# A change to a kernel

A Trainium2 kernel in Tile. Each change is traced through the code before it is run; then its result is given, and at the end why.

## The inputs

From the reference program:

~~~python
D_MODEL = 1024
BATCH = 1
SEQ = 512
DEPTH = 1
DEC_BATCH = 1
DEC_SEQ = 256
PAST_LEN = 128
N_META = 16
NORM_EPS = 1e-6
SSM_WIDTH = D_MODEL // 2
SSM_GROUP = 16
SSM_GROUPS = SSM_WIDTH // SSM_GROUP
SSM_STATE = 64
SSM_DT_MIN = 1e-3
SSM_DT_MAX = 1e-1
RET_HEADS = 4
RET_QK_DIM = 128
RET_V_DIM = 2 * RET_QK_DIM
RET_QK_WIDTH = RET_HEADS * RET_QK_DIM
RET_V_WIDTH = RET_HEADS * RET_V_DIM
RET_CHUNK = 128
ROPE_BASE = 10000.0
D_FF = ((-(-8 * D_MODEL // 3) + 255) // 256) * 256
IN_SPLITS = (SSM_WIDTH, RET_QK_WIDTH, RET_QK_WIDTH, RET_V_WIDTH, RET_V_WIDTH, D_MODEL, D_MODEL)
IN_WIDTH = sum(IN_SPLITS)
IN_SPLIT_POINTS = tuple(sum(IN_SPLITS[:i + 1]) for i in range(len(IN_SPLITS) - 1))
kernel_name = "hybrid_s5_retention_encoder"
_drawn_inputs = setup_inputs
def setup_inputs(seed: int = 0) -> dict:
    key = jax.random.key(seed)
    ks = jax.random.split(key, 24)
    f32 = jnp.float32
    def normal(k, shape):
        return jax.random.normal(k, shape, f32)
    def dense(k, fan_in, fan_out):
        return normal(k, (DEPTH, fan_in, fan_out)) * fan_in ** -0.5
    def gain(k, shape):
        return 1.0 + 0.02 * normal(k, shape)
    ssm_shape = (DEPTH, 2, SSM_GROUPS, SSM_STATE)
    b_shape = (DEPTH, 2, SSM_GROUPS, SSM_STATE, SSM_GROUP)
    c_shape = (DEPTH, 2, SSM_GROUPS, SSM_GROUP, SSM_STATE)
    n_idx = jnp.arange(SSM_STATE, dtype=f32)
    heads = jnp.arange(RET_HEADS, dtype=f32)
    decay_init = jnp.log(2.0 ** (5.0 + heads) - 1.0)
    return {
        "x_prompt": normal(ks[0], (BATCH, SEQ, D_MODEL)),
        "x_sample": normal(ks[1], (DEC_BATCH, DEC_SEQ, D_MODEL)),
        "meta_tokens": 0.5 * normal(ks[2], (N_META, D_MODEL)),
        "norm_mix_g": gain(ks[3], (DEPTH, D_MODEL)),
        "w_in": dense(ks[4], D_MODEL, IN_WIDTH),
        "ssm_lam_re": -0.5 + 0.01 * normal(ks[5], ssm_shape),
        "ssm_lam_im": jnp.pi * n_idx + 0.01 * normal(ks[6], ssm_shape),
        "ssm_log_step": jax.random.uniform(ks[7], (DEPTH, 2, SSM_GROUPS), f32,
                                           math.log(SSM_DT_MIN), math.log(SSM_DT_MAX)),
        "ssm_b_re": normal(ks[8], b_shape) * (2 * SSM_GROUP) ** -0.5,
        "ssm_b_im": normal(ks[9], b_shape) * (2 * SSM_GROUP) ** -0.5,
        "ssm_c_re": 0.5 * normal(ks[10], c_shape),
        "ssm_c_im": 0.5 * normal(ks[11], c_shape),
        "ssm_d": normal(ks[12], (DEPTH, SSM_WIDTH)),
        "w_ssm_glu": dense(ks[13], SSM_WIDTH, 2 * D_MODEL),
        "ret_decay_logit": decay_init + 0.01 * normal(ks[14], (DEPTH, 2, RET_HEADS)),
        "w_ret_out": dense(ks[15], RET_V_WIDTH, D_MODEL),
        "w_out": dense(ks[16], D_MODEL, D_MODEL),
        "norm_ffn_g": gain(ks[17], (DEPTH, D_MODEL)),
        "w_ffn_in": dense(ks[18], D_MODEL, 2 * D_FF),
        "w_ffn_out": dense(ks[19], D_FF, D_MODEL),
        "norm_final_g": gain(ks[20], (D_MODEL,)),
    }
def setup_inputs(seed=0):
    import zlib
    import numpy as np
    out = dict(_drawn_inputs(seed))
    spreads = {}
    factors = {'norm_mix_g': 3.965, 'ssm_lam_re': 8.0, 'norm_ffn_g': 4.087, 'norm_final_g': 2.958}
    for name, (base, spread) in spreads.items():
        noise = np.random.default_rng([zlib.crc32(name.encode()), seed]).standard_normal(out[name].shape)
        drawn = base * np.exp(spread * noise) if base else spread * noise
        out[name] = jnp.asarray(drawn.astype(out[name].dtype))
    for name, factor in factors.items():
        out[name] = (out[name] * factor).astype(out[name].dtype)
    return out
~~~

## The kernel

This version passes the check below. Parts that the changes do not touch are left out, as marked.

~~~python
import math
from collections import deque
import concourse.bass as bass
import concourse.tile as tile
from concourse import mybir
from concourse.masks import make_identity
F32 = mybir.dt.float32
F32R = mybir.dt.float32r
I32 = mybir.dt.int32
AF = mybir.ActivationFunctionType
ALU = mybir.AluOpType
PSUM = bass.MemoryType.PSUM
DRAM = bass.MemoryType.DRAM
D = 1024
NM = 16
SP = 512
SS = 256
NT = SP + SS
NA = NT + NM
KT = D // 128
H = 4
DV = 256
G = 32
DFF = 2816
KF = DFF // 128
EPS = 1e-6
MAGIC = 12582912.0
QSCALE = 128 ** -0.5
SPILL = 10
WR = 3
WH = 6
EARLY = (1, 2)
AH = 6
# ... lines 34 to 46 stand in the diff
    A = nc.scalar
    P = nc.gpsimd
    T = nc.tensor
    def pool(name, bufs=1, side=None, space=None):
        kw = {}
        if space is not None:
            kw["space"] = space
        if side is not None:
            kw["side"] = side
        if space is not DRAM:
            kw["reuse_waits"] = "tile"
        return tc.tile_pool(name=name, bufs=bufs, **kw)
    def raw(t):
        return t.bitcast(F32)
    def mm3(out, l, r, start, stop):
        T.matmul(out, l[0], r[0], start=start, stop=False)
        T.matmul(out, l[0], r[1], start=False, stop=False)
        T.matmul(out, l[1], r[0], start=False, stop=stop)
    def mm(out, l, r, start=True, stop=True):
        T.matmul(out, l, r, start=start, stop=stop)
    def tt(e, out, a, b, op):
        e.tensor_tensor(out=out, in0=a, in1=b, op=op)
    def ts(e, out, a, s1, op0, s2=None, op1=None):
        if op1 is None:
            e.tensor_scalar(out=out, in0=a, scalar1=s1, scalar2=None, op0=op0)
        else:
            e.tensor_scalar(out=out, in0=a, scalar1=s1, scalar2=s2, op0=op0, op1=op1)
    def stt(out, a, s, b, op0, op1):
        V.scalar_tensor_tensor(out=out, in0=a, scalar=s, in1=b, op0=op0, op1=op1)
    def act(out, a, f, **kw):
        A.activation(out=out, in_=a, func=f, **kw)
    MUL, ADD, SUB = ALU.mult, ALU.add, ALU.subtract
    ctx = []
    def enter(cm):
        p = cm.__enter__()
        ctx.append(cm)
# ... lines 83 to 91 left out
    kqscr = dr.tile([2 * H, 128, NA], F32, name="kqscr")
    vscr = dr.tile([H, 128, 6, DV], F32, name="vscr")
    vmscr = dr.tile([H, NM, DV], F32, name="vmscr")
    zscr = dr.tile([H, 128, 6, DV], F32, name="zscr")
    tabscr = dr.tile([H, 128, 6, 256], F32, name="tabscr")
    gascr = dr.tile([KT, 128, NT], F32, name="gascr")
    gbscr = dr.tile([KT, 128, NT], F32, name="gbscr")
# ... lines 99 to 113 left out
    wk = enter(pool("wk"))
    def load(src, p=None):
        if p is None:
            r = wk.tile([128, 1024], F32, name="wraw", tag="wraw", bufs=WR)
# ... lines 118 to 121 left out
    def convert(x, eng=V, p=wk, bufs=WH, tag="w"):
# ... lines 123 to 125 left out
        tt(eng, lo, x, raw(hi), SUB)
        return hi, lo
    def whole(src, **kw):
        box = []
        def first():
            box.append(load(src))
            return convert(box[0][:, 0:512], **kw)
        return [first, lambda: convert(box[0][:, 512:1024], **kw)]
    class Ops:
        def __init__(self, src, ahead):
            self.src, self.q, self.ahead = src, deque(), ahead
        def fill(self, n):
            while len(self.q) < n:
                f = next(self.src, None)
                if f is None:
                    return
                self.q.append(f())
        def next(self):
            self.fill(1)
            w = self.q.popleft()
            self.fill(self.ahead)
            return w
        def two(self):
            return [self.next(), self.next()]
    srcs = [I["win"][i] for i in range(44)] + [I["wro"][0], I["wro"][1]]
    for m in range(KT):
        srcs += ([I["wro"][m + 2]] if m + 2 < KT else []) + [I["wglu"][m]]
    raws = {}
    def fetch(*js):
        for j in js:
            if j < len(srcs) and j not in raws:
                raws[j] = load(srcs[j])
    def plain(j):
        def first():
            fetch(j, j + 1, j + 2)
# ... lines 161 to 169 left out
    def pair_unit(i):
# ... lines 171 to 174 left out
        def p1():
            fetch(j, j + 1, j + 2)
# ... lines 177 to 180 left out
        def p2():
            a11, a12, a21, a22 = pieces()
            tt(P, a11, a21, a11, SUB)
            return convert(a12)
        def p6():
            a11, a12, a21, a22 = pieces()
            w = convert(a11)
            tt(P, a12, a12, a11, SUB)
            tt(P, a11, a22, a11, SUB)
            return w
        def p4():
            w = convert(pieces()[3])
            fetch(j + 3)
            return w
        def p5():
            w = convert(pieces()[2])
            fetch(j + 4)
# ... lines 198 to 200 left out
    def wsl(w, off, n):
        return [x[:, off % 512:off % 512 + n] for x in w[off // 512]]
# ... lines 203 to 233 left out
    n1 = [n1p.tile([128, KT, NA], F32R, name=f"n1{s}") for s in ("hi", "lo")]
# ... lines 235 to 251 left out
    def tmp(n=G, dt=F32):
        nb[0] += 1
        return tp[-1].tile([128, n], dt, name=f"pt{nb[0]}", tag="pt", bufs=44 if tp[-1] is x0 else 12)
    def pexp(x, n):
# ... lines 256 to 263 left out
        stt(r, kf, -0.693359375, x, MUL, ADD)
        yield
        stt(r, kf, 2.12194440e-4, r, MUL, ADD)
# ... lines 267 to 269 left out
        for c in (1.0 / 720, 1.0 / 120, 1.0 / 24, 1.0 / 6, 0.5, 1.0):
            stt(p, p, c, r, ADD, MUL)
# ... lines 272 to 274 left out
        stt(x, p, 1.0, sc.bitcast(F32), ADD, MUL)
        yield
    def together(*gens):
        gens = list(gens)
        while gens:
            for g in list(gens):
                if next(g, gens) is gens:
# ... lines 282 to 289 left out
    def s5_params():
# ... lines 291 to 293 left out
        V.tensor_copy(out=dt, in_=prm[:, 2, :])
# ... lines 295 to 303 left out
        def angle():
# ... lines 305 to 308 left out
            yield from chain(
# ... lines 310 to 312 left out
                lambda: stt(r, kf, -c1, th, MUL, ADD),
                lambda: stt(r, kf, -c2, r, MUL, ADD),
                lambda: stt(r, kf, -c3, r, MUL, ADD),
# ... lines 316 to 318 left out
            def sine():
                ts(V, sn, zz, 1.0 / 362880, MUL)
                yield
                for c in (-1.0 / 5040, 1.0 / 120, -1.0 / 6):
                    stt(sn, sn, c, zz, ADD, MUL)
                    yield
                stt(sn, sn, 1.0, r, ADD, MUL)
                yield
            def cosine():
                ts(V, cs, zz, -1.0 / 3628800, MUL)
                yield
                for c in (1.0 / 40320, -1.0 / 720, 1.0 / 24, -0.5):
                    stt(cs, cs, c, zz, ADD, MUL)
# ... lines 332 to 335 left out
            for _ in range(2):
                s2, c2t = tmp(), tmp()
                yield from chain(
                    lambda: tt(V, c2t, sn, sn, MUL),
                    lambda: stt(s2, sn, 2.0, cs, MUL, MUL),
# ... lines 341 to 355 left out
        def powers():
            for st, n in ((1, 1), (2, 2), (4, 4)):
                ts_ = [x0.tile([128, 4, G], F32, name="pq", tag="pq", bufs=4)[:, :n] for _ in range(4)]
                ar = pw[:, 0, st:st + 1, :].to_broadcast([128, n, G])
                ai_ = pw[:, 1, st:st + 1, :].to_broadcast([128, n, G])
# ... lines 361 to 364 left out
                tt(V, pw[:, 0, st + 1:st + 1 + n, :], ts_[0], ts_[1], SUB)
                yield
                tt(V, pw[:, 1, st + 1:st + 1 + n, :], ts_[2], ts_[3], ADD)
                yield
        bts = [x0.tile([128, G, 16], F32, name="bt", tag="bt", bufs=2) for _ in range(2)]
        def inputs():
            t1, t2, t3, t4, cr, ci, nr = (tmp() for _ in range(7))
            ai = pw[:, 1, 1, :]
            yield from chain(
# ... lines 374 to 379 left out
                lambda: tt(V, t3, t3, t4, SUB),
# ... lines 381 to 387 left out
            tt(P, Bb[:, 0], Bb[:, 0], bts[0], SUB)
# ... lines 389 to 411 left out
    tp.append(x0)
    gmix = x0.tile([128, D], F32, name="gmix")
    braw = x0.tile([128, 2, G, 16], F32, name="braw")
    xts = [x0.tile([128, D], F32, name="xt", tag="xt", bufs=7) for _ in range(7)]
    nxs = [x0.tile([128, D], F32, name="nx", tag="nx", bufs=7) for _ in range(7)]
    rows = [128] * 6 + [NM]
    def load_x(i):
        src = I["meta"]
        if i < 6:
            src = I["xp"][128 * i:128 * i + 128] if i < 4 else I["xs"][128 * (i - 4):128 * (i - 4) + 128]
# ... lines 422 to 425 left out
    nc.sync.dma_start(out=prm, in_=I["s5p"])
    load_x(1)
    nc.sync.dma_start(out=gmix, in_=I["gmix"].to_broadcast([128, D]))
    load_x(2)
    fetch(0)
    load_x(3)
    fetch(1)
# ... lines 433 to 435 left out
    nc.sync.dma_start(out=braw, in_=I["s5b"])
    nc.sync.dma_start(out=Cc, in_=I["s5c"])
    nc.sync.dma_start(out=dcol[32:48], in_=I["s5d"])
    nc.sync.dma_start(out=eye[32:48], in_=I["eye"])
# ... lines 440 to 448 left out
    def scale_row(i):
        n = rows[i]
        stt(nxs[i][:n], xts[i][:n], rs[i][:, 0:1], gmix[:n], MUL, MUL)
    def n1_part(i, hf):
        return [x[:, hf * 4:hf * 4 + 4, 128 * i:128 * i + rows[i]] for x in n1]
    halves = {}
    def to_features(i):
        n = rows[i]
        halves[i] = []
        for hf in range(2):
# ... lines 459 to 462 left out
            halves[i].append(ps[:, :4 * n].rearrange("p (j c) -> p j c", j=4))
    def n1_hi(i):
        for hf, ps in enumerate(halves[i]):
            act(n1_part(i, hf)[0], ps, AF.Copy)
    def n1_lo(i):
        for hf, ps in enumerate(halves[i]):
            hi, lo = n1_part(i, hf)
            tt(V, lo, ps, raw(hi), SUB)
    def proj_block(ps, w, c0, width, kt=KT, act_src=n1, wofs=0, by_pass=False):
        if by_pass:
            for n, (i, j) in enumerate(((0, 0), (1, 0), (0, 1))):
                for k in range(kt):
                    mm(ps[:, :width], wsl(w, wofs + k * 128, 128)[i], act_src[j][:, k, c0:c0 + width],
                       n == 0 and k == 0, n == 2 and k == kt - 1)
            return
        for k in range(kt):
            mm3(ps[:, :width], wsl(w, wofs + k * 128, 128), [x[:, k, c0:c0 + width] for x in act_src],
                k == 0, k == kt - 1)
    def banks(ps):
        return [ps[:, 0], ps[:, 1]]
    def proj_fm(ps, w, meta=0, **kw):
        for b in range(2):
            proj_block(ps[:, b], w, 384 * b, 384 + meta * b, **kw)
    ups, uws = {}, {}
    def u_block(m, b):
        if b == 0:
            ups[m] = [single(), single()] if m == 2 else banks(pair())
        proj_block(ups[m][b], uws[m], 384 * b, 384 + NM * b, by_pass=m == 0 and b == 0)
# ... lines 491 to 502 left out
    def step(n):
        for _ in range(n):
            next(params, None)
# ... lines 506 to 555 left out
    BK = 4
    NB = G // BK
    def bank(b, pwt, t0, Bm, neg):
# ... lines 559 to 575 left out
        tt(P, er, er, tm, ADD if neg else SUB)
        tt(e2, ei, pr, bi, MUL)
        tt(e2, tn, pi, br, MUL)
        tt(e2, ei, ei, tn, SUB if neg else ADD)
        return er9, ei9
    def e_lane():
        def transposed(e):
            et = s5.tile([128, 2, BK, 128], F32, name="et", tag="et", bufs=2)
            for ri in range(2):
                ps = single()
                for g in range(BK):
                    T.transpose(ps[:, g * 128:(g + 1) * 128],
                                e[ri][:, g, 1:9].rearrange("p t h -> p (t h)"), ident)
                act(et[:, ri].rearrange("p g c -> p (g c)"), ps, AF.Copy)
            return et
        es = {0: bank(0, pwE, 0, Bb, False)}
        ets = {}
        yield
        es[1] = bank(1, pwE, 0, Bb, False)
        ets[0] = transposed(es[0])
        V.memset(X[64:128, :, :, 0:2], 0.0)
        V.memset(X[64:128, :, :, 66:67], 0.0)
        yield
        for b in range(NB):
            if b + 2 < NB:
# ... lines 601 to 606 stand in the diff
                psv = ps[:, :396].rearrange("p (g r c) -> p r g c", g=2, r=2)
                for gg in range(2):
                    g = g2 * 2 + gg
                    for ri in range(2):
                        mm(psv[:, ri, gg], et[:, ri, g, :], Vt[:, b * BK + g, :])
                gs = slice(b * BK + g2 * 2, b * BK + g2 * 2 + 2)
                act(X[0:64, :, gs, :], psv[0:64], AF.Copy)
                act(X[64:128, :, gs, 2:66], psv[64:128, :, :, 65:1:-1], AF.Copy)
                V.tensor_copy(out=X[64:128, :, gs, 67:99], in_=psv[64:128, :, :, 98:66:-1])
            if b == NB - 3:
                late_params()
            yield
    def scan_lane():
        Xf = X.rearrange("p r g c -> p (r g) c")
        A8f = A8.rearrange("p k r g -> p k (r g)")
        def step(dst, src, nseq, parts):
            pr = s5.tile([128, 2, 2, 64], F32, name="prod", tag="prod", bufs=1)
            pv = pr[:parts, :nseq]
            sh = [parts, nseq, 2, 64]
            def seqs(s0):
                a = Xf[:parts, :, s0:s0 + 65 * (nseq - 1) + 1:65] if nseq > 1 else Xf[:parts, :, s0:s0 + 1]
                return a.rearrange("p x s -> p s x")
            tt(V, pv, seqs(src)[:, :, None, :].to_broadcast(sh),
               A8f[:parts, None].to_broadcast(sh), MUL)
# ... lines 631 to 637 left out
        V.tensor_copy(out=X[0:64, :, :, 66:67], in_=X[0:64, :, :, 1:2])
# ... lines 639 to 642 left out
    def table_lane():
# ... lines 644 to 647 left out
        for b in range(NB + 2):
# ... lines 649 to 656 left out
            if b > 1:
                gs = slice((b - 2) * BK, (b - 1) * BK)
                ks = kss.pop(b - 2)
                k0 = ks[32:48, :, 0, :]
                tt(V, k0, k0, Dg[32:48, :, gs].rearrange("p h g -> p g h"), ADD)
                kd = kdscr[gs].rearrange("g h l k -> h g l k")
                nc.sync.dma_start(out=kd[:, :, 0:7], in_=ks[16:32, :, 2:9])
                nc.sync.dma_start(out=kd[:, :, 7:8], in_=ks[32:48, :, 0:1])
                nc.sync.dma_start(out=kd[:, :, 8:15], in_=ks[0:16, :, 1:8])
            if 0 < b < NB + 1:
# ... lines 667 to 669 left out
                ks = s5t.tile([48, BK, 9, 16], F32, name="ks", tag="ks", bufs=2)
                for g2 in range(BK // 2):
# ... lines 672 to 678 left out
                    act(ks[:, g2 * 2:g2 * 2 + 2].rearrange("p g j h -> p g (j h)"), psv, AF.Copy)
                kss[b - 1] = ks
# ... lines 681 to 740 left out
    def decay_params():
# ... lines 742 to 750 left out
        V.reciprocal(out=z, in_=z)
# ... lines 752 to 758 left out
        for c in (15, 13, 11, 9, 7, 5, 3):
            stt(s, s, 1.0 / c, zz, ADD, MUL)
# ... lines 761 to 763 left out
        stt(s, s, 1.0, z, ADD, MUL)
        yield
        stt(lgc, s, -2.0, l, MUL, ADD)
# ... lines 767 to 771 left out
        act(carry, lf, AF.Exp, scale=256.0)
        act(wm, lf[:16], AF.Exp, scale=midx[:, 0:1])
    def ret_tables():
        def rt():
            return s5.tile([128, 2, 256], F32, name="rt", tag="ys", bufs=2)
        for h in range(H):
            def dc(j):
                return dcols[:, j, h:h + 1]
            wq, wk_ = rt(), rt()
            act(wq[:, 0], jrow, AF.Exp, scale=dc(0), bias=dc(0))
            act(wq[:, 1], jrow, AF.Exp, scale=dc(4), bias=dc(5))
            yield
            act(wk_[:, 0], jrow, AF.Exp, scale=dc(1), bias=dc(2))
            act(wk_[:, 1], jrow, AF.Exp, scale=dc(3))
            nc.sync.dma_start(out=tabscr[h][:, 2:4], in_=wq)
# ... lines 787 to 789 left out
            dm, dt_ = rt(), rt()
            ts(V, dm, rel, 0.0, ALU.max, dc(0), MUL)
            yield
            ts(V, dt_, rel, 0.0, ALU.min, dc(4), MUL)
            tt(P, dm, dm, dt_, ADD)
            yield
            act(dm, dm, AF.Exp)
            yield
            nc.sync.dma_start(out=tabscr[h][:, 0:2], in_=dm)
# ... lines 799 to 804 left out
    def quarter(r, c):
        return [x[:, KH[r], TH[c]] for x in n1]
    B11, B21, T1, T2, B22, T3, T4 = range(7)
    nops = {B11: quarter(0, 0), B21: quarter(1, 0), B22: quarter(1, 1), T1: quarter(0, 1)}
    def rsum(out, op, c, eng):
        hi, lo = (raw(x[:, c]) for x in nops[op])
        tt(eng, out, hi, lo, ADD)
    def n1_split(op, c, x, eng=V):
        hi, lo = nops[op]
        act(hi[:, c], x, AF.Copy)
        tt(eng, lo[:, c], x, raw(hi[:, c]), SUB)
    def sums_lane():
        for c in range(4):
            b11, b12, b22 = (tc_.tile([128, 384], F32, name=n, tag=n) for n in ("b11", "b12", "b22"))
            rsum(b12, T1, c, P)
            rsum(b22, B22, c, P)
            tt(P, b22, b22, b12, SUB)
            rsum(b11, B11, c, P)
            yield
            n1_split(T3, c, b22)
            tt(P, b11, b11, b22, ADD)
            hi, lo = (raw(x[:, c]) for x in nops[B21])
            tt(P, b12, hi, b11, SUB)
            tt(P, b12, b12, lo, ADD)
            yield
            n1_split(T2, c, b11)
            n1_split(T4, c, b12)
            yield
    dlg = s5.tile([128, 8], F32, name="dlg")
    midx = s5.tile([16, 1], F32, name="midx")
    rel = s5.tile([128, 2, 256], F32, name="rel")
    jrow = s5.tile([128, 256], F32, name="jrow")
    tp.append(s5)
    lanes = {"e": e_lane(), "r": scan_lane(), "s": table_lane(), "y": y_lane(), "d": decay_lane()}
    clock = [0.0]
# ... lines 840 to 846 stand in the diff
        while events and events[0][0] <= clock[0] + 0.01:
            run_event(events.popleft()[1])
    cms = {}
    def run_event(name):
        nonlocal tn1, tc_
        if name == "free":
            for n in "es":
                for _ in lanes[n]:
                    pass
            leave(st_cm)
            leave(sp_cm)
            cms["tn"] = pool("tn1", side="right")
            tn1 = enter(cms["tn"])
            for op in (T4, T3, T2):
                nops[op] = [tn1.tile([128, 4, 384], F32R, name=f"n1t{op}{x}") for x in ("hi", "lo")]
            cms["tc"] = pool("tc", side="right")
            tc_ = enter(cms["tc"])
            lanes["c"] = sums_lane()
        else:
            next(lanes[name], None)
    tn1 = tc_ = None
    def stage():
        return s5.tile([128, NA], F32, name="sgst", tag="sgst", bufs=2)
    def kq_unit(i):
        meta = 0 if i % 2 else NM
        w = ws.two()
        ps = pair()
# ... lines 874 to 882 stand in the diff
        w = []
        for g in ((0, 1), (2, 3), (4, 5, 6)):
            pr = pair()
            ps = [pr[:, 0, :DV], pr[:, 1, :DV]] + ([single()[:NM, :DV]] if len(g) > 2 else [])
            for kh in range(2):
                if len(w) < 4:
                    w += ws.two()
                for p, j in zip(ps, g):
                    for k in range(4 * kh, 4 * kh + 4):
                        mm3(p, [x[:, k, 128 * j:128 * j + rows[j]] for x in n1], wsl(w, k * 256, 256),
                            k == 0, k == KT - 1)
                    yield HALF / 3
            s = stage()
            act(s[:, :512].rearrange("p (j c) -> p j c", j=2), pr[:, :, :DV], AF.Copy)
            nc.sync.dma_start(out=vscr[h][:, g[0]:g[0] + 2], in_=s[:, :512].rearrange("p (j c) -> p j c", j=2))
            if len(g) > 2:
                s = stage()
                act(s[:NM, :DV], ps[2], AF.Copy)
                nc.sync.dma_start(out=vmscr[h], in_=s[:NM, :DV])
    def plain_units():
        for i in range(2 * H):
            yield from kq_unit(i)
        for h in range(H):
            yield from v_unit(h)
    next(lanes["e"])
    u_block(0, 1)
    u_out(0)
    uws[3] = ws.two()
    u_block(1, 1)
    u_out(1)
    u_block(2, 1)
    u_out(2)
# ... lines 915 to 920 stand in the diff
    nc.sync.dma_start(out=rel, in_=I["rel"])
    nc.sync.dma_start(out=jrow, in_=I["jrow"])
    ws.ahead = WH - 2
    passed(0)
    for t in plain_units():
        passed(t)
    passed(1000)
    for g in lanes.values():
        for _ in g:
            pass
    leave(s5_cm)
    leave(cms["tc"])
    def ret_out(ps, w, ks):
        for b in range(2):
            for k in ks:
                mm3(ps[:, b, :384], wsl(w, k * 128, 128),
                    [x[:, k, b * 384:(b + 1) * 384] for x in zT], k == 0, k == KT - 1)
    leave(p1_cm)
    leave(pp_cm)
    pb_cm = pool("pb", bufs=8, space=PSUM)
    pb = enter(pb_cm)
    def bank():
        return pb.tile([128, 512], F32, name="bank", tag="bank")
    gp_cm = pool("gp", side="right")
    gp = enter(gp_cm)
    hp_cm = pool("hp")
    hp = enter(hp_cm)
    def small(name, bufs=1):
        return gp.tile([128, 384], F32, name=name, tag=name, bufs=bufs)
    def gate_pair(i, done):
        def prod(op):
            w = ws.next()
            ps = bank()[:, :384]
            for k in range(4):
                mm3(ps, [x[:, k * 128:(k + 1) * 128] for x in w], [x[:, k, :] for x in nops[op]], k == 0, k == 3)
# ... lines 956 to 962 left out
        yield
        tt(V, u1, prod(T2), q1, ADD)
        yield
        c12 = small("c", 4)
        tt(V, c12, prod(B22), u1, ADD)
        yield
        tt(V, u2, prod(T3), u1, ADD)
        yield
        c21 = small("c", 4)
        tt(V, c21, prod(T4), u2, ADD)
        done(i, 1, 0, c21)
        yield
        c22 = small("c", 4)
        p5 = prod(T1)
        tt(V, c12, p5, c12, ADD)
        done(i, 0, 1, c12)
        tt(V, c22, p5, u2, ADD)
        done(i, 1, 1, c22)
        yield
    def gate_done(i, r, c, x):
        act(x, x, AF.Sigmoid)
        nc.sync.dma_start(out=(gbscr if r else gascr)[i][:, TH[c]], in_=x)
    def gate_pairs():
        for i in range(KT):
# ... lines 987 to 994 stand in the diff
        lo = hp.tile(shape, F32R, name=name + "lo", tag=name + "lo")
        act(hi, src, AF.Copy)
        tt(eng, lo, src, raw(hi), SUB)
        return hi, lo
    def tab(h, name, j):
        t = hp.tile([128, 2, 256], F32, name=name, tag=name)
        nc.sync.dma_start(out=t, in_=tabscr[h][:, 2 * j:2 * j + 2])
        return t
    def rotated(i, n):
        x = hp.tile([128, NA], F32, name="kr", tag="qr" if i % 2 else "kr")
        s = hp.tile([128, NA], F32, name="sw", tag="sw", bufs=2)
        nc.sync.dma_start(out=x[:, :n], in_=kqscr[i][:, :n])
# ... lines 1007 to 1050 stand in the diff
        for j in range(4):
            T.transpose(ps[:, j * 128:(j + 1) * 128], kwT[:, j * 128:(j + 1) * 128], ident)
        kw = hilo("kw", [128, 512], ps)
        ps = bank()
        T.transpose(ps[:16, :128], kr[:, NT:], ident)
        kmw = hp.tile([16, 128], F32, name="kmw", tag="kmw")
        ts(V, kmw, ps[:16, :128], wm[:, h:h + 1], MUL)
        st[h]["kw"] = kw
        st[h]["km"] = hilo("km", [16, 128], kmw)
    def states(h):
        vhi, vlo = st[h]["v"]
        kw = st[h]["kw"]
        S0 = hp.tile([128, DV], F32, name="S0", tag="S0")
        S1 = hp.tile([128, DV], F32, name="S1", tag="S1")
        Sb = hp.tile([128, DV], F32, name="Sb", tag="Sb")
        pm = bank()
        mm3(pm[:, :256], st[h]["km"], st[h]["vm"], True, True)
        act(S0, pm[:, :256], AF.Copy)
        ps = bank()
        for j in range(2):
            mm3(ps[:, :256], [x[:, j * 128:(j + 1) * 128] for x in kw], [vhi[:, j], vlo[:, j]], j == 0, j == 1)
        for j in range(2, 4):
            mm3(ps[:, 256:], [x[:, j * 128:(j + 1) * 128] for x in kw], [vhi[:, j], vlo[:, j]], j == 2, j == 3)
        stt(S1, S0, carry[:, h:h + 1], ps[:, :256], MUL, ADD)
        act(Sb, ps[:, 256:], AF.Copy)
        st[h]["S"] = (S0, S1, Sb)
    def scores(h, ch):
        khl, qhl, dm = st[h]["k"], st[h]["q"], st[h]["dm"]
        ps = bank()
        for s_ in range(2):
            k0 = 256 * ch + 128 * s_
            mm3(ps[:, s_ * 256:(s_ + 1) * 256], [x[:, k0:k0 + 128] for x in khl],
                [x[:, 256 * ch:256 * ch + 256] for x in qhl], True, True)
        sr = hp.tile([128, 512], F32, name="sr", tag="sr", bufs=1)
        tt(V, sr, ps, dm.rearrange("p a b -> p (a b)"), MUL)
        st[h]["s", ch] = hilo("sT", [128, 512], sr)
    def outs(h, ch):
        vhi, vlo = st[h]["v"]
        S0, S1, Sb = st[h]["S"]
        qf, qb = st[h]["qf"], st[h]["qb"]
        shl = st[h]["s", ch]
        po = bank()
        for ct in range(2):
            o = po[:, ct * 256:(ct + 1) * 256]
            ql = slice(128 * ct, 128 * ct + 128)
            for s_ in range(2):
                mm3(o, [x[:, s_ * 256 + 128 * ct:s_ * 256 + 128 * ct + 128] for x in shl],
                    [vhi[:, 2 * ch + s_], vlo[:, 2 * ch + s_]], s_ == 0, False)
            if ch == 0:
                mm(o, qb[:, ql], Sb, False, False)
            mm(o, qf[:, ch, ql], (S1 if ch == 1 else S0), False, True)
        ss = hp.tile([128, 2], F32, name="ssr", tag="ssr", bufs=3)
        zo = hp.tile([128, 2, DV], F32, name="zo", tag="zo", bufs=1)
        for ct in range(2):
            act(zo[:, ct], po[:, ct * 256:(ct + 1) * 256], AF.Square, accum_out=ss[:, ct:ct + 1])
        r = rstd_of(ss, DV, hp, 2)
        for ct in range(2):
# ... lines 1108 to 1147 stand in the diff
    ztp = enter(zt_cm)
    zT = [ztp.tile([128, KT, NT], F32R, name=f"zT{s}") for s in ("hi", "lo")]
    g2_cm = pool("g2", side="right")
    g2 = enter(g2_cm)
    def z_load(h):
        if h < H:
            z = g2.tile([128, 6, DV], F32, name="z", tag="z", bufs=2)
            nc.sync.dma_start(out=z, in_=zscr[h])
            st[h]["z"] = z
    def z_features(h, r, c, sg):
        ps = bank()[:, :384]
        for i in range(3):
            T.transpose(ps[:, i * 128:i * 128 + 128], st[h]["z"][:, 3 * c + i, r * 128:(r + 1) * 128], ident)
        x = g2.tile([128, 384], F32, name="zx", tag="zx", bufs=2)
        tt(V, x, ps, sg, MUL)
        hi, lo = (t[:, 2 * h + r, TH[c]] for t in zT)
        act(hi, x, AF.Copy)
        tt(P, lo, x, raw(hi), SUB)
    todo = deque()
    def g_done(h, r, c, x):
# ... lines 1168 to 1180 stand in the diff
    p1_cm = pool("p1", bufs=4, space=PSUM)
    p1 = enter(p1_cm)
    def bank():
        return single()
    rps = []
    for m in range(2):
        w = ws.two()
        ps = pair()
# ... lines 1189 to 1195 stand in the diff
    leave(cms["tn"])
    leave(n1p_cm)
    wx_cm = pool("wx", side="right")
    wx = enter(wx_cm)
    we_cm = pool("we", side="right")
    we = enter(we_cm)
    mx_cms = [pool(n, side="right") for n in ("mxp2", "mxp1")]
    mxps = [enter(c) for c in mx_cms]
    mx2 = [mxps[0].tile([128, KT, 384], F32R, name=f"mx2{s}") for s in ("hi", "lo")]
    mx1 = [mxps[1].tile([128, KT, 384], F32R, name=f"mx1{s}") for s in ("hi", "lo")]
    gl_cm = pool("glp")
    glp = enter(gl_cm)
    yT = [glp.tile([128, 4, NT], F32R, name=f"yT{s}") for s in ("hi", "lo")]
    for m in range(4):
        yr = wx.tile([128, 8, 97], F32, name="yr", tag="nx2", bufs=2)
        nc.sync.dma_start(out=yr, in_=yscr[128 * m:128 * m + 128])
        for lo_, hi_, c0 in ((0, SP, 0), (SP, NT, 65)):
            n = (hi_ - lo_) // 8
            oh = yT[0][:, m, lo_:hi_].rearrange("p (c t) -> p t c", t=8)
            ol = yT[1][:, m, lo_:hi_].rearrange("p (c t) -> p t c", t=8)
            act(oh, yr[:, :, c0:c0 + n], AF.Copy)
            tt(V, ol, yr[:, :, c0:c0 + n], raw(oh), SUB)
    sgbs = []
    def ret_evac(m):
        ps, w = rps[m]
# ... lines 1221 to 1223 left out
        sgbs.append(sgb)
    for m in range(2):
        ret_out(*rps[m], range(6, KT))
        ret_evac(m)
    for m in range(KT):
        sga = glp.tile([128, 2, 384], F32, name="sga", tag="sga", bufs=1)
        nc.sync.dma_start(out=sga, in_=gascr[m].rearrange("p (b c) -> p b c", b=2))
        if m + 2 < KT:
            w = ws.two()
            ps = pair()
            rps.append((ps, w))
            ret_out(ps, w, range(KT))
# ... lines 1236 to 1246 left out
        for b, mxh in enumerate((mx1, mx2)):
            act(mxh[0][:, m], sg[:, b], AF.Copy)
            tt(V, mxh[1][:, m], sg[:, b], raw(mxh[0][:, m]), SUB)
# ... lines 1250 to 1254 left out
    for i in range(6):
        nc.sync.dma_start(out=hres[:, i], in_=I["xp"][128 * i:128 * i + 128] if i < 4
                          else I["xs"][128 * (i - 4):128 * (i - 4) + 128])
    nc.sync.dma_start(out=gffn, in_=I["gffn"].to_broadcast([128, D]))
# ... lines 1259 to 1263 left out
    def fetch2(m):
        if m < KF and m not in boxes:
            boxes[m] = load(I["wfi"][2 * m]), load(I["wfi"][2 * m + 1], fp if m % 2 else None)
    def ffn_early(m):
        box = []
        def p1():
            box.append(load(I["wfi"][2 * m]))
            return convert(box[0][:, 0:512])
        return [p1, lambda: convert(box[0][:, 512:1024])]
    def ffn_unit(m):
# ... lines 1274 to 1279 left out
        def s2():
            a11, a12, a21, a22 = pieces()
            tt(P, a11, a21, a11, SUB)
# ... lines 1283 to 1290 left out
        def p5():
# ... lines 1292 to 1296 left out
            tt(P, a12, a12, a11, SUB)
# ... lines 1298 to 1300 left out
        def p6():
            a11, a12, a21, a22 = pieces()
            w = convert(a11)
            tt(P, a11, a22, a11, SUB)
# ... lines 1305 to 1312 left out
    def weights_b():
        for kp in range(4):
            yield from whole(I["wo"][0, kp])
        for kp in range(2):
            yield from whole(I["wo"][1, kp])
        for kp in range(2, 4):
            yield from whole(I["wo"][1, kp], p=we, bufs=4, tag="e")
# ... lines 1320 to 1325 left out
    accs = [prs[:, 0, :], prs[:, 1, :]] + [single() for _ in range(4)]
    def mx_tile(i, k):
        return [x[:, k, 128 * (i % 3):128 * (i % 3) + 128] for x in (mx1 if i < 3 else mx2)]
    for k in range(KT):
        w = ws.next()
        for i in range(6):
            mm3(accs[i], mx_tile(i, k), w, k == 0, k == KT - 1)
    ws.ahead = 0
    wos = [ws.next() for _ in range(KT)]
# ... lines 1335 to 1345 left out
    def rows_transposed(nx):
        ps = []
        for hf in range(2):
# ... lines 1349 to 1352 left out
            ps.append(p.rearrange("p (q c) -> p q c", q=4))
        return ps
    def rows_first(ps, j, mid):
        b1 = wx.tile([128, 4, 128], F32, name="b1", tag="b1", bufs=3)
        for op in (B11, B21):
            hi, lo = at(op, j)
            act(hi, ps[op], AF.Copy)
            tt(V, lo, ps[op], raw(hi), SUB)
# ... lines 1361 to 1363 left out
    def rows_second(ps, j, nx, mid):
        b1 = keep[j]
        h21, l21 = (raw(x) for x in at(B21, j))
# ... lines 1367 to 1369 left out
        x3, x4 = (wx.tile([128, 4, 128], F32, name="xc", tag="xc", bufs=2) for _ in range(2))
        def low(e, op, x):
            tt(e, lo[op], x, raw(hi[op]), SUB)
        tt(V, x1, ps[0], b1, SUB)
        act(hi[T1], x1, AF.Copy)
        tt(V, x2, ps[1], x1, SUB)
        act(b1, ps[0], AF.Copy)
        tt(P, x4, h21, x2, SUB)
# ... lines 1378 to 1380 left out
        tt(V, x3, ps[1], b1, SUB)
        act(hi[B22], ps[1], AF.Copy)
        mid()
        tt(V, lo[B22], ps[1], raw(hi[B22]), SUB)
# ... lines 1385 to 1392 left out
    def col_half(i):
        ps = bank8()
        for k in range(KT):
            mm3(ps, mx_tile(i, k), wos[k], k == 0, k == KT - 1)
# ... lines 1397 to 1405 left out
    def scale_rows(i, nx, r):
        stt(nx, hres[:, i], r[:, 0:1], gffn, MUL, MUL)
    def product(op, w):
        ps = bank8()[:, :384]
        for k in range(4):
            mm3(ps, [x[:, k * 128:(k + 1) * 128] for x in w], [x[:, k, :] for x in n2[op]], k == 0, k == 3)
# ... lines 1412 to 1422 left out
        ps = col_half(i)
# ... lines 1424 to 1439 left out
    pre = {(m, op): product(op, ws.next()) for m in EARLY for op in (B11, B21)}
# ... lines 1441 to 1444 left out
    for op in (B11, B21):
        pre[0, op] = product(op, ws.next())
# ... lines 1447 to 1470 left out
    ffscr = dr.tile([SPILL, 128, NT], F32, name="ffscr")
    def prod(op):
        return product(op, ws.next())
# ... lines 1474 to 1499 left out
    for m in range(KF):
        fr = fp.tile([128, NT], F32, name="fr", tag="fr", bufs=KF - SPILL)
        ffs.append(fr)
        if m == KF - 1:
            break
        for _ in gated(m, prod, fr):
            pass
        if m == 3:
            nc.sync.dma_start(out=gfin, in_=I["gfin"].to_broadcast([128, D]))
# ... lines 1509 to 1518 left out
    def fback():
        return f2r.tile([128, NT], F32, name="fback", tag="fback", bufs=SPILL)
# ... lines 1521 to 1525 left out
    def aconv(x, eng):
        hi, lo = ahl()
        act(hi, x, AF.Copy)
        tt(eng, lo, x, raw(hi), SUB)
# ... lines 1530 to 1533 left out
    class Pair:
# ... lines 1535 to 1538 left out
        def load(self, hf):
            src = I["wfo"][hf, self.p]
# ... lines 1541 to 1548 left out
        def rest(self):
            self.w.append(self.load(1))
            for m in (2 * self.p, 2 * self.p + 1):
                if ffs[m] is None:
                    t = fback()
                    nc.sync.dma_start(out=t, in_=ffscr[m])
                    self.f.append(t)
                else:
                    self.f.append(ffs[m])
        def operands(self, op):
# ... lines 1559 to 1563 left out
            elif op == P2:
                tt(P, a21, a21, a22, ADD)
                tt(P, b12, b12, b11, SUB)
                a, b = a12, b21
            elif op == P5:
                tt(P, a11, a21, a11, SUB)
                a, b = a21, b12
            elif op == P6:
                tt(P, b12, b22, b12, SUB)
                tt(P, a12, a12, a11, SUB)
                a, b = a11, b12
            elif op == P3:
                tt(P, b21, b21, b12, SUB)
                tt(P, a11, a22, a11, SUB)
                a, b = a12, b22
            elif op == P7:
                tt(P, b11, b12, b11, SUB)
# ... lines 1581 to 1584 left out
    def f2src():
        for g in groups:
            prs = [Pair(p, j, g is groups[-1]) for j, p in enumerate(g)]
            if g is groups[-1]:
# ... lines 1589 to 1596 left out
    for n in range(1, 5):
        next(tail)
        ops.fill(n)
    for _ in tail:
# ... lines 1601 to 1609 left out
    def finish(i, r, spare=False):
        for q in range(2):
            yo = row_tile()
            cs = slice(512 * q, 512 * q + 512)
            if spare:
                act(yo, hres[:, i, cs], AF.Copy, scale=r[:, 0:1])
                tt(P, yo, yo, gfin[:, cs], MUL)
            else:
                stt(yo, hres[:, i, cs], r[:, 0:1], gfin[:, cs], MUL, MUL)
# ... lines 1619 to 1633 left out
    def products(accs, w, g, k):
        for i in range(3):
            mm3(accs[i], [x[:, 128 * i:128 * i + 128] for x in w[0]], w[1], k == 0, k == len(g) - 1)
    late = deque()
    for g in groups:
        last = g is groups[-1]
        for op in range(6 if last else 7):
            accs = [bank8() for _ in range(3)]
            for k in range(len(g)):
                products(accs, ops.next(), g, k)
                for _ in range(min(len(late), 3)):
                    late.popleft()()
            for i in range(3):
                late.extend(accumulate(op, i, accs[i]))
                if last and op == P2:
                    late.append(lambda i=i: first_half(i, h11(i)))
                if last and op == P7:
                    late.append(lambda i=i: first_half(3 + i, h22(i)))
    g = groups[-1]
    ks = [ops.next() for _ in g]
# ... lines 1654 to 1657 left out
    for i in range(3):
        ps = bank8()
        for k, (a, b) in enumerate(ks):
            mm3(ps, [x[:, 128 * i:128 * i + 128] for x in a], b, k == 0, k == len(g) - 1)
        if i == 0:
            finish(0, rs[0], spare=True)
        while late:
            late.popleft()()
        for f in accumulate(P4, i, ps):
            f()
        rs.append(second_half(3 + i, h21(i)))
# ... lines 1669 to 1678 left out
    act(yo, h21(2), AF.Copy, scale=rs[5][:, 0:1])
# ... lines 1680 to 1686 left out
def layout(x):
# ... lines 1688 to 1691 left out
    def fm(w2):
        k, n = w2.shape
        return w2.reshape(k // 128, 128, n // 128, 128).transpose(2, 1, 0, 3).reshape(n // 128, 128, k)
    def tm(w2):
        k, n = w2.shape
# ... lines 1697 to 1700 left out
    for h in range(H):
        parts += [fk[h:h + 1], fq[h:h + 1]]
    parts += [tv[h] for h in range(H)]
    for m in range(KT):
        parts += [fga[m:m + 1], fgb[m:m + 1]]
    parts.append(fm(g))
# ... lines 1707 to 1713 left out
    def dp(a):
        return np.asarray(a)[0].transpose((0, 2, 1) + tuple(range(3, np.asarray(a).ndim - 1))).reshape(
            (128, G) + np.asarray(a).shape[4:])
# ... lines 1717 to 1724 left out
    pos = np.concatenate([NM + np.arange(SP), NM + np.arange(SS), np.arange(NM)]).astype(f32)
    ang = (pos[None, :] * inv[:, None]).astype(f32).astype(np.float64)
    cs, sn = np.cos(ang), np.sin(ang)
    cosT = np.concatenate([cs, cs], axis=0)
    sinT = np.concatenate([-sn, sn], axis=0)
    p = np.arange(128)[:, None, None]
    rel = np.arange(256)[None, None, :] - p - 128 * np.arange(2)[None, :, None]
    return {
# ... lines 1733 to 1749 left out
        "cosT": c(cosT),
        "sinT": c(sinT),
# ... lines 1752 to 1756 left out
def kernel(**inputs):
# ... lines 1758 to 1761 left out
    ins = {k: nc.dram_tensor(f"in_{k}", a.shape, F32, kind="ExternalInput").ap() for k, a in arrays.items()}
    outs = {
        "yp": nc.dram_tensor("out_yp", (SP, D), F32, kind="ExternalOutput").ap(),
# ... lines 1765 to 1769 left out
    return (r.results[0]["out_yp"].reshape(1, SP, D), r.results[0]["out_ys"].reshape(1, SS, D))
~~~

## The check

Each version is built for the chip and then run in the instruction-level simulator with its race detector on. The run must end, and the outputs must be finite and agree with the reference within bounds. A version can fail by a data race, a semaphore race, a deadlock, NaN or inf, wrong values, a read of memory that it has not written, or a refusal by the build. The simulator fills memory that was never written with NaN and refuses most reads of bytes that still belong to an earlier tile. Tile gives a tile its slot at its first write; tiles of one tag take their slots in the order in which the code first writes them, while other ready work may be reordered; a deadlock over slots is found when the kernel is built. The race detector takes semaphore waits and drains, with what follows from them, as order. Queue order serves between TensorE's matmuls and transposes, except in the row-tile case below; on another engine it does not order a compute instruction's write after an earlier compute instruction's read, whatever the distance. It also counts as data races, when nothing orders them, two engines on one PSUM bank and 32-partition quadrant, reads included; two matmuls from different row tiles of one tiling mode into one bank and quadrant; and two Pool instructions in which different Q7 cores both read or both write the same 16 partitions, the cores being counted from each operand's start partition. A wait on an engine's compute instruction covers its earlier compute instructions. Most reads of SBUF or PSUM bytes last written under another tensor's name are refused, padding included.

## Change 1, to the kernel above

~~~diff
--- before.py
+++ after.py
@@ -34,13 +34,13 @@
 WARM = 24
 NPLAIN = 20
 HALF = 3.84
-E_DT = 1.92
-R_T = (16, 1.2)
-D_T = (20, 1.0)
-S_T = (16, 7.68)
+E_T = (0, 1.2)
+R_T = (20, 1.15)
+D_T = (22, 0.9)
+S_T = (20, 7.0)
 T_FREE = 92
 C_DT = 3.0
-Y_T = (88, 4)
+Y_T = (92, 4)
 N0 = 11
 def build(nc, tc, I, O):
     V = nc.vector
@@ -601,6 +601,7 @@
                 es[b + 2] = bank(b + 2, pwE, 0, Bb, False)
             if b + 1 < NB:
                 ets[b + 1] = transposed(es.pop(b + 1))
+            yield
             et = ets.pop(b)
             for g2 in range(BK // 2):
                 ps = single()
@@ -840,7 +841,7 @@
     def spread(name, t0, dt, n):
         return [(t0 + dt * i, name) for i in range(n)]
     events = deque(sorted(
-        spread("e", 0, E_DT, 8) + spread("r", *R_T, 64) + spread("s", *S_T, 10) + spread("d", *D_T, 90)
+        spread("e", *E_T, 16) + spread("r", *R_T, 64) + spread("s", *S_T, 10) + spread("d", *D_T, 90)
         + [(T_FREE, "free")] + spread("c", T_FREE + 0.1, C_DT, 12) + spread("y", *Y_T, 12), key=lambda e: e[0]))
     def passed(t):
         clock[0] += t
@@ -874,9 +875,14 @@
         s = stage()
         for b in range(2):
             n = 384 + meta * b
-            proj_block(ps[:, b], w, 384 * b, n)
-            act(s[:, 384 * b:384 * b + n], ps[:, b, :n], AF.Copy)
-            yield HALF
+            for kh in range(2):
+                for k in range(4 * kh, 4 * kh + 4):
+                    mm3(ps[:, b, :n], wsl(w, k * 128, 128), [x[:, k, 384 * b:384 * b + n] for x in n1],
+                        k == 0, k == KT - 1)
+                if kh == 0:
+                    yield HALF / 2
+            act(s[:, 384 * b:384 * b + n], ps[:, b, :n], AF.Copy, scale=QSCALE if i % 2 else 1.0)
+            yield HALF / 2
         nc.sync.dma_start(out=kqscr[i][:, :NT + meta], in_=s[:, :NT + meta])
     def v_unit(h):
         ws.ahead = 2
@@ -915,6 +921,7 @@
     u_block(3, 0)
     next(lanes["e"])
     u_block(3, 1)
+    fetch(6)
     u_out(3)
     nc.sync.dma_start(out=dlg, in_=I["dlg"].to_broadcast([128, 8]))
     nc.sync.dma_start(out=midx, in_=I["midx"])
@@ -987,8 +994,6 @@
             yield from gate_pair(i, gate_done)
     cosT = hp.tile([128, NA], F32, name="cosT")
     sinT = hp.tile([128, NA], F32, name="sinT")
-    nc.sync.dma_start(out=cosT, in_=I["cosT"])
-    nc.sync.dma_start(out=sinT, in_=I["sinT"])
     st = [dict() for _ in range(H)]
     def hilo(name, shape, src, eng=V):
         hi = hp.tile(shape, F32R, name=name + "hi", tag=name + "hi")
@@ -1007,44 +1012,57 @@
         nc.sync.dma_start(out=s[0:64, :n], in_=kqscr[i][64:128, :n])
         nc.sync.dma_start(out=s[64:128, :n], in_=kqscr[i][0:64, :n])
         return x[:, :n], s[:, :n]
-    def rope(x, s, n, scale):
-        if scale is None:
-            tt(V, x, x, cosT[:, :n], MUL)
-            tt(P, s, s, sinT[:, :n], MUL)
-        else:
-            stt(x, x, scale, cosT[:, :n], MUL, MUL)
-            stt(s, s, scale, sinT[:, :n], MUL, MUL)
+    def rope(x, s):
+        n = x.shape[1]
+        tt(P, s, s, sinT[:, :n], MUL)
+        tt(V, x, x, cosT[:, :n], MUL)
         tt(V, x, x, s, ADD)
-    def k_prep(h):
-        kr, ks = rotated(2 * h, NA)
-        kw = tab(h, "wk", 2)
-        rope(kr, ks, NA, None)
-        kwT = kw.rearrange("p a b -> p (a b)")
-        tt(P, kwT, kr[:, 0:SP], kwT, MUL)
-        st[h]["kr"], st[h]["kwT"] = kr, kwT
-        st[h]["k"] = hilo("kT", [128, NT], kr[:, :NT])
-    def q_prep(h):
-        qr, qs = rotated(2 * h + 1, NT)
-        wq = tab(h, "wq", 1)
-        rope(qr, qs, NT, QSCALE)
+    def k_load(h):
+        if h < H:
+            st[h]["kr"], st[h]["ks"] = rotated(2 * h, NA)
+            st[h]["kw"] = tab(h, "wk", 2)
+    def k_rope(h):
+        if h < H:
+            kr = st[h]["kr"]
+            rope(kr, st[h]["ks"])
+            kwT = st[h]["kw"].rearrange("p a b -> p (a b)")
+            tt(P, kwT, kr[:, 0:SP], kwT, MUL)
+            st[h]["kwT"] = kwT
+    def k_split(h):
+        st[h]["k"] = hilo("kT", [128, NT], st[h]["kr"][:, :NT])
+    def q_load(h):
+        if h < H:
+            st[h]["qr"], st[h]["qs"] = rotated(2 * h + 1, NT)
+            st[h]["wq"] = tab(h, "wq", 1)
+            st[h]["dm"] = tab(h, "dm", 0)
+    def q_rope(h):
+        rope(st[h]["qr"], st[h]["qs"])
+    def q_split(h):
+        qr, wq = st[h]["qr"], st[h]["wq"]
         st[h]["q"] = hilo("qT", [128, NT], qr)
         tt(P, wq[:, 1], qr[:, 0:256], wq[:, 1], MUL)
         qf = qr.rearrange("p (n c) -> p n c", n=3)
         tt(P, qf, qf, wq[:, 0:1].to_broadcast([128, 3, 256]), MUL)
         st[h]["qf"], st[h]["qb"] = qf, wq[:, 1]
-        st[h]["dm"] = tab(h, "dm", 0)
-    def v_prep(h):
-        vhi = hp.tile([128, 6, DV], F32R, name="vhi", tag="vhi")
-        vlo = hp.tile([128, 6, DV], F32R, name="vlo", tag="vlo")
-        for j in (0, 3):
+    def v_load(h, j):
+        if h < H:
+            if j == 0:
+                vm = hp.tile([16, DV], F32, name="vmr", tag="vmr")
+                nc.sync.dma_start(out=vm, in_=vmscr[h])
+                st[h]["vmr"] = vm
             vr = hp.tile([128, 3, DV], F32, name="vr", tag="vr")
             nc.sync.dma_start(out=vr, in_=vscr[h][:, j:j + 3])
-            act(vhi[:, j:j + 3], vr, AF.Copy)
-            tt(V, vlo[:, j:j + 3], vr, raw(vhi[:, j:j + 3]), SUB)
-        vm = hp.tile([16, DV], F32, name="vmr", tag="vmr")
-        nc.sync.dma_start(out=vm, in_=vmscr[h])
-        st[h]["v"] = (vhi, vlo)
-        st[h]["vm"] = hilo("vm", [16, DV], vm)
+            st[h]["vr"] = vr
+    def v_split(h, j):
+        if j == 0:
+            st[h]["v"] = [hp.tile([128, 6, DV], F32R, name=n, tag=n) for n in ("vhi", "vlo")]
+            st[h]["vm"] = hilo("vm", [16, DV], st[h]["vmr"])
+        vhi, vlo = st[h]["v"]
+        vr = st[h]["vr"]
+        act(vhi[:, j:j + 3], vr, AF.Copy)
+        tt(V, vlo[:, j:j + 3], vr, raw(vhi[:, j:j + 3]), SUB)
+        if j == 0:
+            v_load(h, 3)
     def k_states(h):
         kr, kwT = st[h]["kr"], st[h]["kwT"]
         ps = bank()
@@ -1108,40 +1126,60 @@
             ts(V, zo[:, ct], po[:, ct * 256:(ct + 1) * 256], r[:, ct:ct + 1], MUL)
         nc.sync.dma_start(out=zscr[h][:, 2 * ch:2 * ch + 2], in_=zo)
     ws.ahead = 4
-    k_prep(0)
-    q_prep(0)
-    v_prep(0)
-    for c in range(4):
+    filler = gate_pairs()
+    def f(n=1):
+        for _ in range(n):
+            next(filler, None)
+    def t1_split(c):
         x1, b1 = small("c", 4), small("c", 4)
         rsum(x1, T1, c, V)
         rsum(b1, B11, c, V)
         tt(V, x1, x1, b1, SUB)
         n1_split(T1, c, x1)
-    filler = gate_pairs()
-    def f(n=1):
-        for _ in range(n):
-            next(filler, None)
+    k_load(0)
+    nc.sync.dma_start(out=cosT, in_=I["cosT"])
+    nc.sync.dma_start(out=sinT, in_=I["sinT"])
+    q_load(0)
+    v_load(0, 0)
+    f()
+    t1_split(0)
+    f()
+    t1_split(1)
+    f()
+    t1_split(2)
+    f()
+    t1_split(3)
+    f()
+    k_rope(0)
+    f()
     for h in range(H):
-        f(5)
+        q_rope(h)
+        f()
         k_states(h)
-        f(2)
+        v_split(h, 0)
+        f()
+        k_split(h)
+        q_split(h)
+        f()
+        v_split(h, 3)
+        f()
         scores(h, 2)
         f()
         states(h)
+        k_load(h + 1)
         f()
         outs(h, 2)
         scores(h, 1)
-        if h + 1 < H:
-            k_prep(h + 1)
-        f(2)
+        f()
+        k_rope(h + 1)
+        f()
         outs(h, 1)
         scores(h, 0)
-        f(2)
+        f(3)
         outs(h, 0)
-        if h + 1 < H:
-            q_prep(h + 1)
-            v_prep(h + 1)
-        f()
+        q_load(h + 1)
+        v_load(h + 1, 0)
+        f(1 if h == 0 else 3)
     f(100)
     leave(hp_cm)
     zt_cm = pool("ztp")
@@ -1168,13 +1206,15 @@
         s = g2.tile([128, 384], F32, name="gs", tag="gs", bufs=2)
         act(s, x, AF.Sigmoid)
         tt(P, x, x, s, MUL)
-        todo.append(lambda: z_features(h, r, c, x))
+        todo.append([0, lambda: z_features(h, r, c, x)])
     z_load(0)
     for h in range(H):
         z_load(h + 1)
         for _ in gate_pair(h, g_done):
-            if len(todo) > 1:
-                todo.popleft()()
+            for t in todo:
+                t[0] += 1
+            if todo and todo[0][0] > 2:
+                todo.popleft()[1]()
     leave(pb_cm)
     pp_cm = pool("pp", bufs=2, space=PSUM)
     pp = enter(pp_cm)
@@ -1189,7 +1229,7 @@
         ret_out(ps, w, range(6))
         rps.append((ps, w))
         while todo:
-            todo.popleft()()
+            todo.popleft()[1]()
     man.__exit__(None, None, None)
     leave(g2_cm)
     leave(gp_cm)
~~~

### Trace

1. Hunks in order.
 - Constants: `E_T`, `R_T`, `D_T`, `S_T`, `Y_T` move lane event times.
 - `e_lane` gains a `yield` between `transposed` and the X matmuls (tags `et`, er/ei, X).
 - `events` takes 16 "e" entries.
 - `kq_unit` unrolls `proj_block`, yields inside an open PSUM group and scales odd `i` by `QSCALE`.
 - `fetch(6)` is added (tag `wraw`, 3 slots).
 - The cosT/sinT loads move.
 - Head preparation is split into load, rope and split parts (tags kr, qr, sw, wk, wq, dm, vr, vmr, vhi, vlo, kT, qT).
 - `t1_split` interleaves with the gate filler (tag `c`, 4 slots; n1 quarter T1).
 - `todo` holds `[age, fn]` (tags `c`, `z`).
 - The leftover drain uses `[1]`.

2. E lane. `NB` = 8. Two explicit `next(lanes["e"])` calls consume the first two yields. The loop now has two yields a trip, so 16 events finish trip 7: event 1 is the first half of b=0, event 2 its matmuls, event 16 the matmuls of b=7. The last time is 15*1.2 = 18.0, and r and s start at 20, d at 22. X is therefore completely written, in code order, before `scan_lane` reads it. `late_params()` falls at event 12 (t = 13.2), before the table lane. At the new yield `et` b and b+1 are live, which is two of `bufs=2`, and no later `et` is written before b is read.

3. Does y or r cross "free" badly? R events with t <= 92 are k = 0..62, so 63 precede the first y event; before, 16+1.2k <= 88 gave 61. The second y event (96) follows all 64, as it did at 92 before. The y lane therefore sees at least as much scan as before at each trip. The 64th r event (92.45) now follows "free", which leaves `st_cm` and `sp_cm`. The printed scan takes `prod` from `s5`; where X and A8 live, and how many yields the scan has, is left out. This remains a small open point.

4. Table and decay lanes. S ends at 20+63 = 83, before the first y at 92, and "free" drains it anyway. D has 78 events done by 92 against 69 by 88 before; the `rt()` tiles use tag `ys`. The body of y is not printed, so its use of that tag is not judged.

5. `kq_unit`. `ps[:, b, :n]` stays one bank: n is 384 or 400. `start` is only at k=0 and `stop` only at k=7. The yield after k=3 lets lane matmuls run, but they write `single()` tiles in other banks. The Trainium skill's PSUM page limits the clearing of has_written bits to the bank holding the output, so the open group survives. `s` is first written after the b=0 group. Time still sums to HALF per block.

6. Scale. Layout appends `fk[h:h+1], fq[h:h+1]`, so odd i is q, and q is read from `kqscr[2h+1]`. The old `stt(x, x, scale, cosT)` on x and s is now a scale before storage; rope is linear in x and s, so values match. K keeps 1.0.

7. `fetch(6)`. `plain(3)` has already fetched 3, 4 and 5 by the time `uws[3]` is popped. A load of 6 needs the slot of 3, whose two conversions precede it in code. If the lookahead already fetched 6, `j not in raws` skips it; item 6 cannot already be consumed with the six `w` slots partly held by `uws[3]`.

8. cosT and sinT are written after `k_load(0)` and first read in `k_rope(0)`: written first, under their own names.

9. Single-slot tags in hp: is any new tile written before its predecessor's last reader in code?
 - kr and wk: `k_load(h+1)` follows `k_states(h)`, `k_split(h)` and `states(h)`, the last readers.
 - qr, wq, dm: `q_load(h+1)` follows `outs(h, 0)` and `scores(h, 0)`.
 - sw (2 slots): order k0, q0, k1, q1. k1 follows `k_rope(0)`; q1 follows `q_rope(0)` and `k_rope(1)`.
 - vr: `v_load(h, 3)` comes after the two reads of half 0; `v_load(h+1, 0)` after `v_split(h, 3)`.
 - vhi, vlo, kT, qT: written for h+1 after `outs(h, 0)`.
 - vmr: reloaded after its `hilo`.
 For h+1 = 4 the guards return. No cycle over slots forms.

10. Order of values. `q_rope`, then `q_split` takes `qT` before the in-place `qf` product; `wq[:, 1]` uses the unscaled qr first. `k_states(h)` sets `st[h]["kw"]` only after `k_rope` used the table under that key. `v_split(h, 3)` precedes `scores`, `states` and `outs`.

11. T1 versus filler. The visible gate order is T2, B22, T3, T4, T1, with B11 and B21 needed beforehand; the left-out part may hold one more yield. Before `t1_split(3)` four `f()` run: with seven yields they reach B22, with six T3. `prod(T1)` comes at step 6 or 7, after `t1_split(3)`. `rsum(x1, T1, c)` reads what no product altered. The sums lane, which also read T1, was drained earlier.

12. Tag `c` there: `x1` and `b1` are released inside `t1_split`; only c12 is held across yields. The peak is 3 of 4, and slots come from a free pool. Total f calls exceed the pair yields, but `next(filler, None)` tolerates that.

13. `todo` ages. Take seven yields: c11 enters before y2 and pops at y4; c21 enters before y6 and pops at y1'; c12 and c22 enter before y7 and pop at y2' and y3'. Live `c` tiles: c12, c21, c22 at y7, then c12, c22, c11' at y2'. Three of four, so no stall.

14. Tag `z`, 2 slots: `z_load(h+1)` is emitted while three readers of z(h-1) remain deferred. Does its DMA block what releases it? The deferred transposes follow products B11', B21' and T2'. With `ws.ahead = 4` those weights are converted before the `z_load`, and the pair's raws were fetched by then. Hence the releasing transposes need nothing behind that DMA. The old rule also left two readers over (c12, c22), so this stretches it by one product.

15. Final drain. Leftovers after h=3 are rows 6 and 7 of zT only. `ret_out(ps, w, range(6))` reads rows 0..5, all emitted by then; the drain precedes `range(6, KT)`. `bank()` is `single()` there, enough for 384 columns.

16. Engine rules. Pool instructions touch SBUF tiles from partition 0 only; rope's inputs on V start in the same quadrant. No new PSUM operand reaches Pool.

17. Weighing. No fault follows from a printed line. The riskiest access is the `z` slot reuse, closed by the four weights converted ahead; behind it is the r event after "free", which rests on unseen pools. The forecast is a pass.

Verdict before the run: it passes the check (chance of passing: 85 in 100).

### Result

The version passed the check.

## Why change 1 passed

A near version read memory that it had not written, or went out of bounds:

~~~text
RuntimeError: Attempt to read data for sbuf tensor vhi_3723 (id: 530) accessed memory that's potentially conflicting with
  - rel_612 (line 836, 
~~~

From that version to this one:

~~~diff
--- before.py
+++ after.py
@@ -1162,5 +1162,5 @@
         q_split(h)
         f()
-        v_split(h, 1)
+        v_split(h, 3)
         f()
         scores(h, 2)
~~~

Nothing printed breaks. The place closest to breaking is the split of `v_prep` into `v_load` and `v_split`: `vhi` and `vlo` are `[128, 6, DV]` tiles, now filled by two calls sharing one single-slot `vr`.

`v_split(h, 0)` writes blocks 0 to 2 and then calls `v_load(h, 3)`, so `vr` holds source blocks 3 to 5. `v_split(h, 3)` writes `vhi[:, j:j + 3]`, blocks 3 to 5. All six are written before any reader: `states` takes `vhi[:, j]` for j = 0 to 3, and `outs` takes `vhi[:, 2 * ch + s_]`, which is 4 and 5 at ch = 2. The old `for j in (0, 3):` had covered both halves in one place.

The near version calls `v_split(h, 1)`. That writes blocks 1 to 3, with the data of 3 to 5, and leaves 4 and 5 unwritten. `states` still finds written bytes, wrong in blocks 1 to 3. The first reader of 4 and 5 is likely `outs(0, 2)`; the message names the tensor, not the instruction. It says `vhi_3723` read bytes conflicting with `rel_612`, a tile of the earlier pool `s5`, which agrees.

The deciding rule, from the check and the message: most reads of bytes that still belong to an earlier tile are refused, this one included. What the chip would return there is not run.

The trace in hindsight. Step 10 decided the relevant place: "`v_split(h, 3)` precedes `scores`, `states` and `outs`", with step 9 on `vr`. Neither counted blocks 0:3 plus 3:6 against the reads, so the coverage of `vhi` was assumed.

Step 16, "from partition 0 only", is false as worded: in `late_params` a Pool multiply writes `Dg[32:48]`, from partition 32. It holds for the changed Pool lines. Step 9 names `states(h)` among the last readers of kr and wk, but `states` reads the `kw` and `km` splits that `k_states(h)` made; the slot order stands.

The other counts recompute correctly: 16 e events ending at 18.0, 63 and 61 r events, 78 and 69 decay events, three and two deferred z readers.

Steps 3, 4, 7, 11, 12, 13 and 14 lean on left-out lines (scan pools, y lane, `plain`, start of `gate_pair`). The pass settles the r event after "free" for the simulator only; the z slots were settled when the kernel was built.

To carry over. When a loop that fills a tile in parts is split into separate calls, add up the block ranges each call writes and compare them with every index later read, before checking order and slots.
